# A change to a kernel

A Trainium2 kernel in raw Bass. Each change is traced through the code before it is run; then its result is given, and at the end why.

## The inputs

From the reference program:

~~~python
D_MODEL = 1024
BATCH = 1
SEQ = 512
DEPTH = 1
EPS = 1e-6
N_SUB = 3
D_FF = 2816
CHUNK = 64
HG_HEADS = 4
HG_DK = 128
HG_DV = 128
HG_QK = HG_HEADS * HG_DK
HG_WIDTH = HG_HEADS * HG_DV
GLA_HEADS = 4
GLA_DK = 64
GLA_DV = 128
GLA_K = GLA_HEADS * GLA_DK
GLA_V = GLA_HEADS * GLA_DV
GLA_RANK = 16
GLA_NORMALIZER = 16.0
IN_SPLITS = (HG_QK, HG_QK, HG_WIDTH, HG_WIDTH,
             GLA_K, GLA_K, GLA_V, GLA_V, GLA_RANK,
             D_MODEL, D_MODEL)
IN_WIDTH = sum(IN_SPLITS)
IN_OFFSETS = tuple(int(o) for o in np.cumsum(IN_SPLITS)[:-1])
kernel_name = 'hybrid_hgrn2_gla_macaron_adaln'
_drawn_inputs = setup_inputs
def setup_inputs(seed: int = 0) -> dict:
    key = jax.random.key(seed)
    ks = jax.random.split(key, 20)
    D = D_MODEL
    def w(k, shape, fan_in, s=1.0):
        return jax.random.normal(k, shape, jnp.float32) * (s * fan_in ** -0.5)
    return {
        'x': jax.random.normal(ks[0], (BATCH, SEQ, D), jnp.float32),
        'c': jax.random.normal(ks[1], (BATCH, D), jnp.float32),
        'w_ada': w(ks[2], (DEPTH, D, N_SUB * 3 * D), D, 0.5),
        'b_ada': 0.02 * jax.random.normal(ks[3], (DEPTH, N_SUB * 3 * D), jnp.float32),
        'norm_gains': 1.0 + 0.02 * jax.random.normal(ks[4], (DEPTH, N_SUB, D), jnp.float32),
        'ffn1_w_in': w(ks[5], (DEPTH, D, 2 * D_FF), D),
        'ffn1_w_down': w(ks[6], (DEPTH, D_FF, D), D_FF),
        'w_in_mix': w(ks[7], (DEPTH, D, IN_WIDTH), D),
        'w_gk_up': w(ks[8], (DEPTH, GLA_RANK, GLA_K), GLA_RANK),
        'b_gk_up': 0.1 * jax.random.normal(ks[9], (DEPTH, GLA_K), jnp.float32),
        'lb_logits': 0.5 * jax.random.normal(ks[10], (DEPTH + 1, HG_QK), jnp.float32),
        'hg_norm': 1.0 + 0.02 * jax.random.normal(ks[11], (DEPTH, HG_DV), jnp.float32),
        'gla_norm': 1.0 + 0.02 * jax.random.normal(ks[12], (DEPTH, GLA_DV), jnp.float32),
        'w_up_hg': w(ks[13], (DEPTH, HG_WIDTH, D), HG_WIDTH),
        'w_up_gla': w(ks[14], (DEPTH, GLA_V, D), GLA_V),
        'w_out': w(ks[15], (DEPTH, D, D), D),
        'ffn2_w_in': w(ks[16], (DEPTH, D, 2 * D_FF), D),
        'ffn2_w_down': w(ks[17], (DEPTH, D_FF, D), D_FF),
        'final_norm': 1.0 + 0.02 * jax.random.normal(ks[18], (D,), jnp.float32),
    }
def setup_inputs(seed=0):
    import zlib
    import numpy as np
    out = dict(_drawn_inputs(seed))
    spreads = {}
    factors = {'b_ada': 3.137,
     'norm_gains': 8.0,
     'b_gk_up': 8.0,
     'lb_logits': 8.0,
     'hg_norm': 8.0,
     'gla_norm': 8.0,
     'final_norm': 2.906}
    for name, (base, spread) in spreads.items():
        noise = np.random.default_rng([zlib.crc32(name.encode()), seed]).standard_normal(out[name].shape)
        drawn = base * np.exp(spread * noise) if base else spread * noise
        out[name] = __import__('jax').numpy.asarray(drawn.astype(out[name].dtype))
    for name, factor in factors.items():
        out[name] = (out[name] * factor).astype(out[name].dtype)
    return out
~~~

## The kernel

This version passes the check below. Parts that the changes do not touch are left out, as marked.

~~~python
from contextlib import ExitStack
import concourse.bass as bass
from concourse import mybir
def trunk_program(nc, x, c, w_ada, b_ada, norm_gains, ffn1_w_in, ffn1_w_down, w_in_mix, w_gk_up, b_gk_up,
                  lb_logits, hg_norm, gla_norm, w_up_hg, w_up_gla, w_out, ffn2_w_in, ffn2_w_down,
                  final_norm, out):
    F32, F32R, BF16, I8 = mybir.dt.float32, mybir.dt.float32r, mybir.dt.bfloat16, mybir.dt.int8
    ACT, ALU = mybir.ActivationFunctionType, mybir.AluOpType
    ds = bass.ds
    P = 128
    T = x.shape[1]
    D = x.shape[2]
    DB = D // P
    TT = T // P
    FF = ffn1_w_down.shape[1]
    FB = FF // P
    CW = 256
    NP = FF // CW
    CHUNK = 64
# ... lines 20 to 22 left out
    UNIT = DB * CW
# ... lines 24 to 37 left out
    N_OUT = N_END + 12
    N_F2IN = N_OUT + 3
    N_F2DOWN = N_F2IN + 2 * NP
    mix_at = {}
    for j, (kind, _, half) in enumerate(MIX):
# ... lines 43 to 45 left out
    with ctx:
        def sb(name, shape, dt=F32):
            return ctx.enter_context(nc.sbuf_tensor(name, shape, dt))
        def sem(name):
            return ctx.enter_context(nc.semaphore(name))
        X = sb("X", [P, DB, T])
        RAW = [sb(f"RAW{s}", [P, UNIT]) for s in range(2)]
        WH = [sb(f"WH{s}", [P, UNIT], F32R) for s in range(2)]
        WL = [sb(f"WL{s}", [P, UNIT], F32R) for s in range(2)]
        S = sb("S", [P, T])
        PT = sb("PT", [P, 124])
        PST = sb("PST", [124, P])
        MOD = sb("MOD", [P, 9 * DB])
        AV = sb("AV", [P, 4, DB])
        GATE = sb("GATE", [P, 3, DB])
        COND = sb("COND", [P, DB])
        IDENT = sb("IDENT", [P, P])
        ONES = sb("ONES", [P, P])
        MASKF = sb("MASKF", [P, 64])
        MASK = sb("MASK", [P, 6, 64], I8)
        MASKD = sb("MASKD", [P, P], I8)
# ... lines 67 to 72 stand in the diff
        LBD = sb("LBD", [P, HEADS])
        GT = sb("GT", [P, 2, NC])
        FT = sb("FT", [P, 2, NC])
        GKW = sb("GKW", [RANK, 256])
        H_BYTES = DB * T * 4
        ARENA = 106496
        arena = sb("arena", [P, (ARENA + 2 * H_BYTES) // 4])
        base = arena_offset(nc, arena)
        def place(name, shape, offset, dt=F32):
            return nc.alloc_sbuf_tensor_at(name, shape, dt, offset=base + offset)
        HO = ARENA
        HH = place("HH", [P, DB, T], HO, F32R)
        HL = place("HL", [P, DB, T], HO + H_BYTES, F32R)
        OUTT = place("OUTT", [P, TT, D], HO)
        UH = place("UH", [P, FB, T], 0, F32R)
        UL = place("UL", [P, FB, T], FB * T * 4, F32R)
        NT = 2 * FB * T * 4 - 8192
        TN = place("TN", [P, 2, T], NT)
        HFULL = place("HFULL", [P, 2, T], NT + 4096)
# ... lines 92 to 97 stand in the diff
        LWL = [place("LWL0", [P, LAST_K[0], CW], HO + H_BYTES + 5 * 2048, F32R),
               place("LWL1", [P, LAST_K[1], CW], HO + H_BYTES + 4 * 2048, F32R)]
        ADAW = [place(f"ADAW{s}", [P, 2, AW], 94208 + 4096 * s) for s in range(2)]
        YF = [place(f"YF{s}", [P, T], 94208 + 2048 * s) for s in range(2)]
        ACC = place("ACC", [P, AW], 102400)
        ADA0 = place("ADA0", [P, 2, DB, 2, AW], 0)
        XST = place("XST", [P, TT, D], 65536)
        ACC0 = [place("ACC0a", [P, 2 * AW], NT), place("ACC0b", [P, 2 * AW], 2 * FB * T * 4)]
# ... lines 106 to 129 left out
        PS = ctx.enter_context(nc.psum_tensor("PS", [P, 8, 512], F32))
        PC_C, PC_BADA, PC_GAIN, PC_FINAL, PC_HGN, PC_GLN, PC_BGK, PC_LB = 0, 8, 80, 104, 112, 113, 114, 116
        raw_in = [sem("raw_in0"), sem("raw_in1")]
        unit_hi = sem("unit_hi")
        unit_lo = sem("unit_lo")
        unit_done = sem("unit_done")
# ... lines 136 to 160 left out
        av_ready, t_ready = sem("av_ready"), sem("t_ready")
        h_hi, h_lo = sem("h_hi"), sem("h_lo")
        silu_done, umul_done = sem("silu_done"), sem("umul_done")
        u_hi, u_lo = sem("u_hi"), sem("u_lo")
# ... lines 165 to 177 left out
        n_done, rs_ln, rs_ready = sem("n_done"), sem("rs_ln"), sem("rs_ready")
        yf_ready, y_hi, y_lo = sem("yf_ready"), sem("y_hi"), sem("y_lo")
        sig_done, merge = sem("sig_done"), sem("merge")
        m_hi, m_lo = sem("m_hi"), sem("m_lo")
        fin_y, fin_t, fin_ev = sem("fin_y"), sem("fin_t"), sem("fin_ev")
# ... lines 183 to 188 stand in the diff
            return n % 2
        def raw_value(n):
            ups = sum(1 for q in range(4) if N_END + 3 * q + 2 <= n and slot(N_END + 3 * q + 2) == slot(n))
            return 16 * (n // 2 + 1 + ups)
        def blocks(ap, size):
            return ap.rearrange("p (n b) -> p n b", b=size)
        PREPS = [dict(q=QHG[:, h, :], k=KHG[:, h, :], c=CHG[:, h, :]) for h in range(HEADS)] + \
                [dict(q=QGL[:, g, :], k=KGL[:, g, :], c=CGL[:, g, :]) for g in range(2)]
# ... lines 197 to 213 left out
        ORDER = ("E0 E1 a0 b0 E2 V0 A0 E3 a1 Q0 b1 T0 E4 U0 V1 A1 Q1 E5 T1 a2 U1 b2 E6 V2 A2 E7 Q2 a3 T2 b3 U2 E8 "
                 "V3 G0 G1 A3 E9 Q3 a4 T3 E10 b4 U3 V4 A4 E11 E12 Q4 V5 A5 a5 T4 b5 U4 Q5 E13 V6 T5 A6 U5 E14 Q6 "
                 "V7 T6 A7 U6 S0 Q7 T7 U7").split()
        X0_BANK = (0, 1, 2, 4, 5, 7, 4, 5)
        HT = T // 2
        SACC_LAST = (None, 9, 19)
        PE_TERMS = ((1,), ())
        TN0_BANK = (4, 5, 7, 2)
        def half_t(th):
# ... lines 223 to 228 stand in the diff
        for src in (c.rearrange("a (n p) -> (a n) p", p=P), b_ada.rearrange("a (n p) -> (a n) p", p=P),
                    norm_gains[0].rearrange("g (n p) -> (g n) p", p=P), final_norm.rearrange("(n p) -> n p", p=P),
                    hg_norm, gla_norm, b_gk_up.rearrange("a (n p) -> (a n) p", p=P),
                    lb_logits.rearrange("a (n p) -> (a n) p", p=P)):
            small.append((PST[row:row + src.shape[0], :], src))
            row += src.shape[0]
        block = ctx.enter_context(nc.Block())
        @block.sync
        def _(sp):
            def load(n, nslot, dst_cols, src, wait=None):
                if wait is not None:
                    sp.wait_ge(unit_lo, wait)
                sp.dma_start(dst_cols, src).then_inc(raw_in[nslot], 16)
# ... lines 242 to 264 left out
            for n, col in ((0, 0), (1, FF)):
                sp.dma_start(raw(n)[:, KH:DB, :], cols(w1, col, KH, KH)).then_inc(raw_in[n], 16)
# ... lines 267 to 333 left out
        def _(pool):
# ... lines 335 to 340 left out
            def done(ins):
# ... lines 342 to 389 left out
        def _(pe):
            mm = nc.tensor.matmul
            def weights(n, width=CW):
                hi = WH[slot(n)][:, :].rearrange("p (k c) -> p k c", c=width)
                lo = WL[slot(n)][:, :].rearrange("p (k c) -> p k c", c=width)
                return hi, lo
            def three(ps, whi, wlo, ahi, alo, start, stop):
                mm(ps, whi, ahi, start=start, stop=False)
                mm(ps, whi, alo, start=False, stop=False)
                return mm(ps, wlo, ahi, start=False, stop=stop)
            def unit(n, value, banks, ahi, alo, kb0=0, nk=DB, first=True, last=True, wait_h=None,
                     width=CW, before=None):
                pe.wait_ge(unit_lo, value)
                whi, wlo = weights(n, width)
# ... lines 404 to 414 left out
            def unit_x(n, value, banks, ahi, alo, kb0=0, nk=DB, first=True):
                pe.wait_ge(unit_lo, value)
                whi, wlo = weights(n)
# ... lines 418 to 423 left out
            def unit_v(n, banks, before):
                pe.wait_ge(unit_lo, n + 1)
                whi, wlo = weights(n)
                for t in range(TT):
                    ps = PS[:, banks[t // 2], (t % 2) * CW:(t % 2 + 1) * CW]
# ... lines 429 to 451 left out
            def half_sum(g, th):
                ps = PS[:, 7 - th, half_t(th)]
# ... lines 454 to 462 left out
            def first_units(n0, banks, g):
                for th in range(2):
                    for u in range(2):
                        n = n0 + u
                        pe.wait_ge(unit_lo, n + 1)
                        whi, wlo = weights(n)
# ... lines 469 to 534 left out
            def first_pair():
                for n in range(2):
                    pe.wait_ge(low_lo, n + 1)
                    whi, wlo = weights(n)
# ... lines 539 to 559 left out
                for n in range(2):
                    pe.wait_ge(unit_lo, n + 1)
                    whi, wlo = weights(n)
# ... lines 563 to 568 left out
                    ins.then_inc(unit_done, 1)
            def swiglu_in(base_n, which, with_ada, first=0):
                with pe.Fori(first, NP) as i:
                    for half in range(2):
                        n = base_n + half
                        if half == 0:
                            pe.wait_ge(silu_done, 1 + NP * which + i)
                        else:
                            pe.wait_ge(umul_done, 1 + NP * which + i)
                        unit(n, 2 * i + n + 1, (2 * half, 2 * half + 1), HH, HL, wait_h=0 if half == 0 and first == 0 else None,
                             before=ada_reduce_at(5, 3 * DB + DB * i, 2 + i) if with_ada and half == 0 else None)
            def down_pair(n0, q, value0, x_value, which, after_first=None):
# ... lines 581 to 586 stand in the diff
                    if piece == 2 and q == 1:
                        unit_x(n0 + piece, value0 + piece, banks, UH, UL, kb0, nk, first=False)
                    else:
                        unit(n0 + piece, value0 + piece, banks, UH, UL, kb0, nk, first=piece == 0, last=piece == 2)
                    if piece == 0 and after_first is not None:
                        after_first()
            first_pair()
            for half in range(2):
                n = N_F1IN + half
                pe.wait_ge(silu_done if half == 0 else umul_done, 2)
                unit(n, n + 3, (2 * half, 2 * half + 1), HH, HL)
            swiglu_in(N_F1IN, 0, True, first=2)
            pe.wait_ge(u_lo, NP)
            pe.wait_ge(u_hi, NP - 1)
            pe.wait_ge(silu_done, 1 + NP)
# ... lines 602 to 607 left out
            for piece in range(2):
                n = N_F1DOWN + 9 + piece
                pe.wait_ge(unit_lo, n + 1)
                whi, wlo = weights(n)
# ... lines 612 to 618 left out
                ins.then_inc(unit_done, 1)
# ... lines 620 to 622 left out
            def score_levels(a, g):
                p, r = prep_of(a), rows_of(a)
                bank = 4 + g % 2
# ... lines 626 to 717 left out
            for pair in range(DB // 2):
# ... lines 719 to 730 left out
                pe.wait_ge(unit_lo, n + 3)
                whi, wlo = weights(n + 2)
# ... lines 733 to 738 left out
                ins.then_inc(unit_done, 1)
# ... lines 740 to 744 left out
            for pair in range(3):
                n = N_OUT + pair
                pe.wait_ge(xready, 18 + 2 * pair - 2)
                if pair == 1:
                    ada_reduce(DB * (NP + 7), NP + 6)
                    unit_x(n, n + 1, (2, 3), MH, ML)
                else:
# ... lines 752 to 761 stand in the diff
                    for b in (b0, b0 + 1):
                        pe.wait_ge(fin_y, b + 1)
                        if b >= 2:
                            pe.wait_ge(fin_ev, b - 1)
                        for t in range(TT):
# ... lines 767 to 794 left out
            for piece in range(3):
                n = N_F2DOWN + 9 + piece
                pe.wait_ge(unit_lo, n + 1)
                whi, wlo = weights(n)
# ... lines 799 to 811 left out
                if piece < 2:
                    ins.then_inc(unit_done, 1)
# ... lines 814 to 817 left out
        def _(act):
# ... lines 819 to 827 left out
            def split_hi(n, raw_val, done_val=None, size=UNIT):
                act.wait_ge(raw_in[slot(n)], raw_val)
                if done_val is not None:
                    act.wait_ge(unit_done, done_val)
                A(WH[slot(n)][:, 0:size], RAW[slot(n)][:, 0:size], ACT.Copy).then_inc(unit_hi, 1)
            def down_size(piece):
                return (UNIT, UNIT, (FB - 16) * CW)[piece]
            def square(b, x_val, sq_free, ap=None):
                act.wait_ge(xready, x_val)
                act.wait_ge(sacc, sq_free)
                A(SG[:, b % 2, :], ap, ACT.Square).then_inc(sq_ready, 1)
            def rms(g):
                act.wait_ge(ssq_done, g + 1)
                A(RMS[:, :], PS[:, 7, :], ACT.Ln, bias=EPST[:, 0:1], scale=1.0 / D).then_inc(x_ln, 1)
                act.wait_ge(x_ln, g + 1)
                A(RMS[:, :], RMS[:, :], ACT.Exp, scale=-0.5).then_inc(x_rms, 1)
            def half_rms(g, th):
                done = 2 * g + th
                act.wait_ge(ssq_done, done)
                A(RMS[:, half_t(th)], PS[:, 7 - th, half_t(th)], ACT.Ln, bias=EPST[:, 0:1], scale=1.0 / D).then_inc(x_ln, 1)
                act.wait_ge(x_ln, done)
                A(RMS[:, half_t(th)], RMS[:, half_t(th)], ACT.Exp, scale=-0.5).then_inc(x_rms, 1)
            def half_square(b, th, x_val):
                act.wait_ge(xready, x_val)
                A(SG[:, b % 2, half_t(th)], X[:, b, half_t(th)], ACT.Square).then_inc(sq_ready, 1)
            def half_block(g, th, b):
                if th == 0 and b == (5 if g == 1 else 4):
# ... lines 855 to 861 stand in the diff
                    act.wait_ge(raw_in[slot(n)], raw_value(n))
                    act.wait_ge(unit_done, n - 1)
                half = UNIT // 2
                cut = slice(part * half, (part + 1) * half)
                A(WH[slot(n)][:, cut], RAW[slot(n)][:, cut], ACT.Copy).then_inc(unit_hi if part else next_half, 1)
# ... lines 867 to 889 left out
            def last_split_hi(e):
                act.wait_ge(last_in, 16 * (e + 1))
                A(LWH[e][:, :, :], LRAW[e][:, :, :], ACT.Copy).then_inc(last_hi, 1)
            def norm_blocks(g):
                act.wait_ge(av_ready, g + 1)
                for b in range(DB):
                    act.wait_ge(t_ready, DB * g + b + 1)
# ... lines 897 to 901 left out
                    A(HH[:, b, :], TN[:, b % 2, :], ACT.Identity, bias=sh, scale=a).then_inc(h_hi, 1)
# ... lines 903 to 911 left out
            A(COND[:, :], PT[:, PC_C:PC_C + DB], ACT.Silu).then_inc(cond_ready, 1)
# ... lines 913 to 970 left out
            def swiglu_in(base_n, which):
                with act.Fori(0, NP) as i:
                    n = base_n
                    act.wait_ge(unit_done, 2 * i + n + 1)
                    act.wait_ge(u_lo, 1 + NP * which + i)
                    A(SG[:, :, :], PS[:, 0:2, :], ACT.Silu).then_inc(silu_done, 1)
                    split_hi(n + 2, 16 * i + raw_value(n + 2), 2 * i + n + 1)
                    split_hi(n + 3, 16 * i + raw_value(n + 3), 2 * i + n + 2)
                    act.wait_ge(umul_done, 1 + NP * which + i + 1)
                    A(UH[:, ds(2 * i, 2), :], SG[:, :, :], ACT.Copy).then_inc(u_hi, 1)
# ... lines 981 to 1017 left out
            def evacuate(j):
# ... lines 1019 to 1023 left out
                ps = PS[:, mix_banks(j)[0]:mix_banks(j)[0] + 2, :]
# ... lines 1025 to 1093 left out
            def decay_gla(g):
# ... lines 1095 to 1098 left out
                A(S[:, :], PS[:, 6 + g, :], ACT.Abs, bias=PT[:, PC_BGK + g:PC_BGK + g + 1]).then_inc(gk_abs, 1)
                act.wait_ge(gk_abs, g + 1)
                self_wait(A(S[:, :], S[:, :], ACT.Exp, scale=-1.0))
                A(S[:, :], S[:, :], ACT.Ln, bias=ONES[:, 0:1]).then_inc(gk_ln, 1)
# ... lines 1103 to 1124 left out
            for pair in range(DB // 2):
# ... lines 1126 to 1134 left out
                A(MH[:, 2 * pair:2 * pair + 2, :], RG[0][:, :, :], ACT.Copy).then_inc(m_hi, 1)
            tables[0] = "sigmoid"
            exp_ln_tables()
            for pair in range(3):
                n = N_OUT + pair
                for b in (2 * pair, 2 * pair + 1):
                    square(b, 18 + b + 1, 19 + b, X[:, b, :])
                if pair < 2:
                    split_hi(n + 2, raw_value(n + 2), n + 1)
                if pair == 0:
# ... lines 1145 to 1151 stand in the diff
            n = N_F2DOWN + 9
            split_hi(n + 2, raw_value(n + 2), n + 1, down_size(2))
            final_copy(4)
            final_copy(5)
            def tail_r(th):
                two = R4[:, 2 * th:2 * th + 2]
                act.wait_ge(ssq_done, 6 + th)
                A(two, PS[:, 2 + th, 0:2], ACT.Ln, bias=EPST[:, 0:1], scale=1.0 / D).then_inc(fin_ln, 1)
                act.wait_ge(fin_ln, 1 + th)
                A(two, two, ACT.Exp, scale=-0.5).then_inc(fin_r, 1)
            def tail_scale(th):
                t = 2 * th
                act.wait_ge(fin_r, 1 + th)
                A(OUTT[:, t, 0:6 * P], OUTT[:, t, 0:6 * P], ACT.Copy, scale=R4[:, t:t + 1]).then_inc(fin_a, 1)
                act.wait_ge(fin_t, 8 + 2 * th)
                A(OUTT[:, t, 6 * P:D], PS[:, TAIL_BANK[th][0], 0:2 * P], ACT.Copy, scale=R4[:, t:t + 1]).then_inc(fin_a, 1)
# ... lines 1168 to 1179 left out
        def _(dve):
# ... lines 1181 to 1186 left out
            def split_lo(n, value, done_val=None, size=UNIT):
                if done_val is not None:
                    dve.wait_ge(unit_done, done_val)
                dve.wait_ge(unit_hi, value)
                s = slot(n)
                V.tensor_tensor(WL[s][:, 0:size], RAW[s][:, 0:size], WH[s][:, 0:size].bitcast(F32), ALU.subtract)\
                    .then_inc(unit_lo, 1)
            def add_square(b, sq_val, acc_val):
                dve.wait_ge(sq_ready, sq_val)
                dve.wait_ge(sacc, acc_val)
                V.tensor_tensor(S[:, :], S[:, :], SG[:, b % 2, :], ALU.add).then_inc(sacc, 1)
            def clear_s():
                V.memset(S[:, :], 0.0).then_inc(sacc, 1)
            def normalise(g):
                dve.wait_ge(x_rms, g + 1)
                def lo(b):
                    if b == 0:
                        dve.wait_ge(av_ready, g + 1)
                        dve.wait_ge(t_ready, DB * g + 1)
                        self_wait(V.tensor_scalar(HFULL[:, 0, :], TN[:, 0, :], AV[:, g, 0:1],
                                                  MOD[:, 3 * DB * g:3 * DB * g + 1], ALU.mult, ALU.add))
                    dve.wait_ge(h_hi, DB * g + b + 1)
                    V.tensor_tensor(HL[:, b, :], HFULL[:, b % 2, :], HH[:, b, :].bitcast(F32), ALU.subtract).then_inc(h_lo, 1)
                for b in range(DB):
                    if b >= 2:
                        dve.wait_ge(h_hi, DB * g + b - 1)
                    V.tensor_tensor(TN[:, b % 2, :], X[:, b, :], RMS[:, :], ALU.mult).then_inc(t_ready, 1)
                    if b:
                        lo(b - 1)
                lo(DB - 1)
# ... lines 1217 to 1232 stand in the diff
                V.tensor_tensor(LWL[e][:, :, :], LRAW[e][:, :, :], LWH[e][:, :, :].bitcast(F32), ALU.subtract)\
                    .then_inc(last_lo, 1)
            def next_lo(n, part):
                half = UNIT // 2
                cut = slice(part * half, (part + 1) * half)
                if part == 0:
                    dve.wait_ge(unit_done, n - 1)
                    dve.wait_ge(next_half, 1 if n == N_MIX + 1 else 2)
                else:
                    dve.wait_ge(unit_hi, n + 1)
                ins = V.tensor_tensor(WL[slot(n)][:, cut], RAW[slot(n)][:, cut], WH[slot(n)][:, cut].bitcast(F32), ALU.subtract)
                if part:
                    ins.then_inc(unit_lo, 1)
            def half_add_square(b, th, sq_val, acc_val):
                dve.wait_ge(sq_ready, sq_val)
                dve.wait_ge(sacc, acc_val)
                V.tensor_tensor(S[:, half_t(th)], S[:, half_t(th)], SG[:, b % 2, half_t(th)], ALU.add).then_inc(sacc, 1)
# ... lines 1250 to 1277 left out
            def scale_vector(g):
                V.scalar_tensor_tensor(AV[:, g, :], MOD[:, 3 * DB * g + DB:3 * DB * g + 2 * DB], 1.0,
                                       PT[:, PC_GAIN + DB * g:PC_GAIN + DB * (g + 1)], ALU.add, ALU.mult).then_inc(av_ready, 1)
# ... lines 1281 to 1379 left out
            def swiglu_step(base_n, which, i, bias, piece):
                n = base_n
                split_lo(n + 2, 2 * i + n + 3, 2 * i + n + 1)
                if bias:
                    add_ada_bias(i, 2)
                if piece:
                    ada_piece(i + 3, 32 * i - 32, DB * i + 3 * DB)
                dve.wait_ge(silu_done, 1 + NP * which + i + 1)
                dve.wait_ge(unit_done, 2 * i + n + 2)
                V.tensor_tensor(SG[:, :, :], SG[:, :, :], PS[:, 2:4, :], ALU.mult).then_inc(umul_done, 1)
                split_lo(n + 3, 2 * i + n + 4, 2 * i + n + 2)
                dve.wait_ge(u_hi, NP * which + i + 1)
                V.tensor_tensor(UL[:, ds(2 * i, 2), :], SG[:, :, :], UH[:, ds(2 * i, 2), :].bitcast(F32),
                                ALU.subtract).then_inc(u_lo, 1)
# ... lines 1394 to 1404 left out
            def down(base_n, i, gate, sq0, sacc0, half0, last=False, ada=False, qs=(0, 1)):
                for q in qs:
                    for piece in range(3):
# ... lines 1408 to 1417 left out
                        if not (last and q == 1 and piece >= 1):
                            nxt = (piece + 2) % 3
                            size = (FB - 16) * CW if nxt == 2 and not (q == 1 and piece > 0) else UNIT
                            split_lo(n + 2, 6 * i + n + 3, 6 * i + n + 1, size)
                        if ada and piece == 0:
                            done = NP + 3 + 2 * i + q
# ... lines 1424 to 1439 left out
            def decays(p):
# ... lines 1441 to 1454 left out
                t1 = cc.rearrange("p (n b) -> p n b", b=CHUNK)[:, :, CHUNK - 1]
# ... lines 1456 to 1489 left out
            def copy_near(a):
                for g in range(3):
                    dve.wait_ge(score_done, 6 * a + g + 1)
                    for j in range(2):
# ... lines 1494 to 1496 left out
                        ps = PS[:, 4 + g % 2, 256 * j:256 * (j + 1)].rearrange("p (i n h) -> p i n h", i=TT, h=h)
# ... lines 1498 to 1551 left out
            for pair in range(DB // 2):
                for b in range(3):
# ... lines 1554 to 1556 left out
                    if b == 2:
                        dve.wait_ge(unit_done, n + 1)
                        dve.wait_ge(sig_done, 1 + 2 * pair + 2)
                        for br in range(2):
                            V.tensor_tensor(RG[br][:, :, :], RG[br][:, :, :], PS[:, 4 + 2 * br:6 + 2 * br, :],
                                            ALU.mult).then_inc(merge, 1)
                        dve.wait_ge(merge, 1 + 3 * pair + 2)
                        V.tensor_tensor(RG[0][:, :, :], RG[0][:, :, :], RG[1][:, :, :], ALU.add).then_inc(merge, 1)
# ... lines 1565 to 1567 left out
                V.tensor_tensor(ML[:, 2 * pair:2 * pair + 2, :], RG[0][:, :, :],
                                MH[:, 2 * pair:2 * pair + 2, :].bitcast(F32), ALU.subtract).then_inc(m_lo, 1)
            clear_s()
            scale_vector(2)
            for pair in range(3):
                n = N_OUT + pair
                for m in range(2):
# ... lines 1575 to 1577 left out
                    else:
                        dve.wait_ge(unit_done, n + 1)
# ... lines 1580 to 1584 left out
                        add_square(b, 18 + b + 1, 20 + b)
                if pair < 2:
                    split_lo(n + 2, n + 3, n + 1)
                if pair == 0:
                    last_split_lo(1)
                if pair == 1:
# ... lines 1591 to 1599 stand in the diff
            n = N_F2DOWN + 9
            split_lo(n + 2, n + 3, n + 1, (FB - 16) * CW)
            def tail_add(b, th):
                V.scalar_tensor_tensor(X[:, b, half_t(th)], PS[:, FIN_BANK[th][b - 6], half_t(th)], GATE[:, 2, b:b + 1],
                                       X[:, b, half_t(th)], ALU.mult, ALU.add).then_inc(xready, 1)
            def tail_gain(b, th):
                dve.wait_ge(xready, 28 + b + 1 + 2 * th)
                V.tensor_scalar(YF[b % 2][:, half_t(th)], X[:, b, half_t(th)], PT[:, PC_FINAL + b:PC_FINAL + b + 1], None,
                                ALU.mult).then_inc(fin_y, 1)
            def tail_square(th):
                dve.wait_ge(sq_ready, 28 + 7 + 2 * th)
                dve.wait_ge(sacc, 30 + 6 + th)
                V.tensor_tensor(S[:, half_t(th)], S[:, half_t(th)], SG[:, 0, half_t(th)], ALU.add).then_inc(sacc, 1)
            def tail_scale(th):
                t = 2 * th + 1
                dve.wait_ge(fin_r, 1 + th)
                V.tensor_scalar(OUTT[:, t, 0:6 * P], OUTT[:, t, 0:6 * P], R4[:, t:t + 1], None, ALU.mult).then_inc(fin_v, 1)
# ... lines 1617 to 1657 left out
~~~

## The check

Each version is built for the chip and then run in the instruction-level simulator with its race detector on. The run must end, and the outputs must be finite and agree with the reference within bounds. A version can fail by a data race, a semaphore race, a deadlock, NaN or inf, wrong values, a read of memory that it has not written, or a refusal by the build. The simulator fills memory that was never written with NaN and refuses most reads of bytes that still belong to an earlier tile. The race detector takes semaphore waits and drains, with what follows from them, as order. Queue order serves between TensorE's matmuls and transposes, except in the row-tile case below; on another engine it does not order a compute instruction's write after an earlier compute instruction's read, whatever the distance. It also counts as data races, when nothing orders them, two engines on one PSUM bank and 32-partition quadrant, reads included; two matmuls from different row tiles of one tiling mode into one bank and quadrant; and two Pool instructions in which different Q7 cores both read or both write the same 16 partitions, the cores being counted from each operand's start partition. A wait on an engine's compute instruction covers its earlier compute instructions. Most reads of SBUF or PSUM bytes last written under another tensor's name are refused, padding included.

## Change 1, to the kernel above

~~~diff
--- before.py
+++ after.py
@@ -67,6 +67,7 @@
         RST = sb("RST", [P, T], BF16)
         R4 = sb("R4", [P, TT])
         SS = sb("SS", [P, TT])
+        SHD = sb("SHD", [P, DB // 2])
         EPST = sb("EPST", [P, 1])
         LB = sb("LB", [P, HEADS])
         OML = sb("OML", [P, HEADS])
@@ -92,6 +93,14 @@
         SG = place("SG", [P, 2, T], 2 * FB * T * 4)
         RMS = place("RMS", [P, T], 104448)
         TNH = place("TNH", [P, 4, T // 2], 94208)
+        UF = place("UF", [P, FB, T], FB * T * 4)
+        UF_FROM = 5
+        TN3 = place("TN3", [P, DB, T], 4096)
+        TS = place("TS", [P, 4, 4, T // 2], 69632)
+        TH = place("TH", [P, 3, 4, T // 2], 2 * UF_FROM * T * 4, F32R)
+        TL = place("TL", [P, 3, 4, T // 2], 2 * UF_FROM * T * 4 + 12288, F32R)
+        SW = place("SW", [P, 4, 4 * P], 98304)
+        P5 = place("P5", [P, 2, T // 2], 94208)
         LAST_K = (FB - 16, DB)
         LRAW = [place("LRAW0", [P, LAST_K[0], CW], HO + 2 * 2048), place("LRAW1", [P, LAST_K[1], CW], HO)]
         LWH = [place("LWH0", [P, LAST_K[0], CW], HO + 5 * 2048, F32R), place("LWH1", [P, LAST_K[1], CW], HO + 4 * 2048, F32R)]
@@ -183,6 +192,10 @@
         fin_v, fin_a = sem("fin_v"), sem("fin_a")
         fin_ln, fin_r = sem("fin_ln"), sem("fin_r")
         out_dma = sem("out_dma")
+        shift_diff, t_made = sem("shift_diff"), sem("t_made")
+        tok_hi, tok_lo = sem("tok_hi"), sem("tok_lo")
+        s_made, op_hi, op_lo = sem("s_made"), sem("op_hi"), sem("op_lo")
+        prod, seed_b, p5_out, seed_c, c22 = sem("prod"), sem("seed_b"), sem("p5_out"), sem("seed_c"), sem("c22")
         dve_self, act_self = sem("dve_self"), sem("act_self")
         LEVELS = [64, 32, 16, 8, 4, 2]
         def slot(n):
@@ -223,6 +236,15 @@
             return slice(th * HT, (th + 1) * HT)
         TAIL_BANK = ((4, 5), (0, 1))
         FIN_BANK = ((2, 3), (6, 7))
+        ROW = slice(HT, T)
+        SEVEN_FROM = 2
+        OP = dict(a11=(1, 0), a12=(1, 1), s1=(1, 2), s2=(1, 3), s3=(0, 0), s4=(0, 1), a22=((0, 2), (0, 3)))
+        def quarter_of(ap, kh, th):
+            return ap[:, 4 * kh:4 * kh + 4, th * HT:(th + 1) * HT]
+        def unit_of(i, half):
+            return 2 * i + half + N_F2IN
+        def seven(i, half):
+            return 2 * i + half - 2 * SEVEN_FROM
         def mix_banks(j):
             return (2, 3) if j % 2 == 0 else (0, 1)
         small, row = [], 0
@@ -581,6 +603,9 @@
                 banks = (2 * q, 2 * q + 1)
                 pe.wait_ge(xready, x_value)
                 for piece, (kb0, nk) in enumerate(((0, 8), (8, 8), (16, FB - 16))):
+                    if piece == 1 and which == 1:
+                        pe.wait_ge(u_lo, 1 + NP + 8)
+                        pe.wait_ge(u_hi, NP + 8)
                     if piece == 2:
                         pe.wait_ge(u_lo, 1 + NP * (which + 1))
                         pe.wait_ge(u_hi, NP * (which + 1))
@@ -752,10 +777,58 @@
                     unit(n, n + 1, (0, 1), MH, ML, before=merged if pair == 0 else None)
             pe.wait_ge(xready, 18 + 2 * 3 - 2)
             last_unit(1, MH, ML, 0, True, (1, 0, 6))
+            def second_pair():
+                for half in range(2):
+                    n = unit_of(1, half)
+                    pe.wait_ge(unit_lo, n + 1)
+                    whi, wlo = weights(n)
+                    for k in range(DB):
+                        for m in range(2):
+                            bank = 4 + 2 * half + m
+                            w = slice(m * P, (m + 1) * P)
+                            ins = three(PS[:, bank, :], whi[:, k, w], wlo[:, k, w], HH[:, k, :], HL[:, k, :], k == 0,
+                                        k == DB - 1)
+                    ins.then_inc(unit_done, 1)
+            def product(bank, op, bhi, blo, start, signal):
+                place_in, at_ = op
+                for k in range(4):
+                    w = slice(4 * P * at_ + P * k, 4 * P * at_ + P * (k + 1))
+                    hi, lo = WH[place_in][:, w], WL[place_in][:, w]
+                    for j, (wt, at_tokens) in enumerate(((hi, bhi), (hi, blo), (lo, bhi))):
+                        ins = mm(PS[:, bank, ROW], wt, at_tokens[:, k, :], start=start and k == 0 and j == 0,
+                                 stop=k == 3 and j == 2, skip_group_check=True)
+                ins.then_inc(signal, 1)
+            def seven_products(i, half):
+                u = seven(i, half)
+                c11, c12, c21, c22_ = (4 * half + j for j in range(4))
+                b11, b21, b22 = ((quarter_of(HH, kh, th), quarter_of(HL, kh, th)) for kh, th in ((0, 0), (1, 0), (1, 1)))
+                t1, t2, t4 = ((TH[:, j, :, :], TL[:, j, :, :]) for j in range(3))
+                t3 = quarter_of(HH, 0, 1), quarter_of(HL, 0, 1)
+                if half == 0:
+                    pe.wait_ge(silu_done, 1 + NP + i)
+                else:
+                    pe.wait_ge(umul_done, 1 + NP + i)
+                pe.wait_ge(op_lo, 3 * u + 2)
+                product(c11, OP["a11"], *b11, True, prod)
+                product(c22_, OP["s1"], *t1, True, prod)
+                pe.wait_ge(seed_b, u + 1)
+                product(c21, OP["s2"], *t2, False, prod)
+                product(c11, OP["a12"], *b21, False, prod)
+                pe.wait_ge(op_lo, 3 * u + 3)
+                pe.wait_ge(seed_c, u + 1)
+                product(c21, OP["s3"], *t3, False, prod)
+                product(c12, OP["s4"], *b22, False, prod)
+                pe.wait_ge(unit_lo, unit_of(i, half) + 1)
+                pe.wait_ge(c22, u + 1)
+                product(c21, OP["a22"][half], *t4, False, unit_done)
             first_units(N_F2IN, ((0, 1), (2, 3)), 2)
-            swiglu_in(N_F2IN, 1, False, first=1)
-            pe.wait_ge(u_lo, 2 * NP)
-            pe.wait_ge(u_hi, 2 * NP - 1)
+            second_pair()
+            pe.wait_ge(tok_lo, 4)
+            with pe.Fori(SEVEN_FROM, NP) as i:
+                for half in range(2):
+                    seven_products(i, half)
+            pe.wait_ge(u_lo, 1 + NP + UF_FROM)
+            pe.wait_ge(u_hi, NP + UF_FROM)
             pe.wait_ge(silu_done, 1 + 2 * NP)
             def untranspose(b0):
                 def go():
@@ -855,7 +928,8 @@
                     act.wait_ge(last_done, g)
                 j = DB * th + b
                 act.wait_ge(t_ready, DB + 2 * DB * (g - 1) + j + 1)
-                A(HH[:, b, half_t(th)], TNH[:, j % 4, :], ACT.Identity, bias=MOD[:, 3 * DB * g + b:3 * DB * g + b + 1])\
+                normed = TNH[:, j % 4, :] if g == 1 else TN3[:, b, half_t(th)]
+                A(HH[:, b, half_t(th)], normed, ACT.Identity, bias=MOD[:, 3 * DB * g + b:3 * DB * g + b + 1])\
                     .then_inc(h_hi, 1)
             def next_hi(n, part):
                 if part == 0:
@@ -1145,7 +1219,112 @@
                     last_split_hi(1)
             last_blocks(2, 18, 19, N_F2IN + 1)
             silu_tables()
-            swiglu_in(N_F2IN, 1)
+            def token_hi(j):
+                act.wait_ge(t_made, (1, 5, 9, 13)[j])
+                if j == 1:
+                    act.wait_ge(unit_done, unit_of(1, 1) + 1)
+                A(quarter_of(HH, 0, 1) if j == 1 else TH[:, (0, None, 1, 2)[j], :, :], TS[:, j, :, :], ACT.Copy)\
+                    .then_inc(tok_hi, 1)
+            def silu(i, ps):
+                n = unit_of(i, 0)
+                act.wait_ge(unit_done, n + 1)
+                act.wait_ge(umul_done, 1 + NP + i)
+                if isinstance(i, int):
+                    act.wait_ge(u_lo, 1 + NP + min(i, UF_FROM))
+                else:
+                    act.wait_ge(u_lo, 1 + NP + UF_FROM)
+                A(SG[:, :, :], ps, ACT.Silu).then_inc(silu_done, 1)
+            def u_high(i):
+                act.wait_ge(umul_done, 1 + NP + i + 1)
+                A(UH[:, ds(2 * i, 2), :], SG[:, :, :], ACT.Copy).then_inc(u_hi, 1)
+            def low_columns(n):
+                return RAW[slot(n)][:, :].rearrange("p (k c) -> p k c", c=CW)[:, :, 0:P]
+            def last_quarter(n):
+                return RAW[slot(n)][:, :].rearrange("p (k c) -> p k c", c=CW)[:, 4:8, P:CW]
+            def operand(tiles, op):
+                return tiles[op[0]][:, 4 * P * op[1]:4 * P * (op[1] + 1)]
+            def sums_hi(u, j, freed):
+                act.wait_ge(s_made, 4 * u + 3 + j)
+                act.wait_ge(*freed)
+                A(WH[1 - j][:, 8 * P * (1 - j):8 * P * (2 - j)], SW[:, 2 * j:2 * j + 2, :].rearrange("p s c -> p (s c)"),
+                  ACT.Copy).then_inc(op_hi, 1)
+            def columns_hi(n, raw_val, freed):
+                act.wait_ge(raw_in[slot(n)], raw_val)
+                act.wait_ge(*freed)
+                A(WH[1][:, 0:8 * P].rearrange("p (k c) -> p k c", c=P), low_columns(n), ACT.Copy).then_inc(op_hi, 1)
+            def last_quarter_hi(n, raw_val, half, freed):
+                act.wait_ge(raw_in[slot(n)], raw_val)
+                act.wait_ge(*freed)
+                A(operand(WH, OP["a22"][half]).rearrange("p (k c) -> p k c", c=P), last_quarter(n), ACT.Copy)\
+                    .then_inc(unit_hi, 1)
+            def seed_p6(i, half):
+                u = seven(i, half)
+                act.wait_ge(prod, 6 * u + 1)
+                A(PS[:, 4 * half + 2, ROW], PS[:, 4 * half, ROW], ACT.Copy).then_inc(seed_b, 1)
+            def keep_p5(i, half):
+                u = seven(i, half)
+                act.wait_ge(prod, 6 * u + 2)
+                A(P5[:, half, :], PS[:, 4 * half + 3, ROW], ACT.Copy).then_inc(p5_out, 1)
+            def raw_due(i, half):
+                return 16 * i + raw_value(N_F2IN + half)
+            def seven_ahead(i, half):
+                u, nxt = seven(i, half), (i, 1) if half == 0 else (i + 1, 0)
+                due = raw_due(*nxt)
+                n = N_F2IN + nxt[1]
+                last_quarter_hi(n, due, nxt[1], (unit_done, unit_of(i, half) - 1))
+                sums_hi(u + 1, 0, (prod, 6 * u + 3))
+                columns_hi(n, due, (prod, 6 * u + 4))
+                sums_hi(u + 1, 1, (prod, 6 * u + 6))
+            act.wait_ge(unit_done, unit_of(0, 0) + 1)
+            act.wait_ge(u_lo, 1 + NP)
+            A(SG[:, :, :], PS[:, 0:2, :], ACT.Silu).then_inc(silu_done, 1)
+            split_hi(unit_of(1, 0), raw_value(unit_of(1, 0)), unit_of(0, 0) + 1)
+            token_hi(0)
+            split_hi(unit_of(1, 1), raw_value(unit_of(1, 1)), unit_of(0, 1) + 1)
+            u_high(0)
+            token_hi(2)
+            token_hi(3)
+            silu(1, PS[:, 4:6, :])
+            first7 = unit_of(SEVEN_FROM, 0)
+            sums_hi(0, 0, (unit_done, unit_of(1, 0) + 1))
+            columns_hi(first7, raw_value(first7), (unit_done, unit_of(1, 0) + 1))
+            token_hi(1)
+            seed_p6(2, 0)
+            keep_p5(2, 0)
+            sums_hi(0, 1, (unit_done, unit_of(1, 1) + 1))
+            last_quarter_hi(first7, raw_value(first7), 0, (unit_done, unit_of(1, 1) + 1))
+            u_high(1)
+            seven_ahead(2, 0)
+            def gate_and_up(i, split, ahead=True):
+                seed_p6(i, 0)
+                keep_p5(i, 0)
+                if split:
+                    u_high(i - 1)
+                seven_ahead(i, 0)
+                up_part(i, ahead)
+            def up_part(i, ahead=True):
+                seed_p6(i, 1)
+                keep_p5(i, 1)
+                silu(i, PS[:, 0:4, ROW])
+                if ahead:
+                    seven_ahead(i, 1)
+            up_part(2)
+            with act.Fori(3, UF_FROM + 1) as i:
+                gate_and_up(i, True)
+            with act.Fori(UF_FROM + 1, NP - 1) as i:
+                gate_and_up(i, False)
+            gate_and_up(NP - 1, False, ahead=False)
+            last7 = seven(NP - 1, 1)
+            n = N_F2DOWN
+            act.wait_ge(raw_in[slot(n)], raw_value(n))
+            act.wait_ge(prod, 6 * last7 + 3)
+            A(WH[slot(n)][:, UNIT // 2:UNIT], RAW[slot(n)][:, UNIT // 2:UNIT], ACT.Copy).then_inc(op_hi, 1)
+            act.wait_ge(prod, 6 * last7 + 4)
+            A(WH[slot(n)][:, 0:UNIT // 2], RAW[slot(n)][:, 0:UNIT // 2], ACT.Copy).then_inc(unit_hi, 1)
+            split_hi(n + 1, raw_value(n + 1), n)
+            for i in range(UF_FROM, NP):
+                act.wait_ge(umul_done, 1 + NP + i + 1)
+                A(UH[:, 2 * i:2 * i + 2, :], UF[:, 2 * i:2 * i + 2, :], ACT.Copy).then_inc(u_hi, 1)
             down(N_F2DOWN, 0, 28, 29, final=True)
             exp_ln_tables()
             down(N_F2DOWN, 1, 28, 29, final=True, qs=(0,))
@@ -1217,16 +1396,18 @@
             def half_add(b, th, gate):
                 V.scalar_tensor_tensor(X[:, b, half_t(th)], PS[:, b - 4 + 2 * th, half_t(th)], GATE[:, gate, b:b + 1],
                                        X[:, b, half_t(th)], ALU.mult, ALU.add).then_inc(xready, 1)
+            def normed(g, th, b):
+                return TNH[:, (DB * th + b) % 4, :] if g == 1 else TN3[:, b, half_t(th)]
             def half_norm(g, th, b):
                 j = DB * th + b
-                if j >= 4:
+                if g == 1 and j >= 4:
                     dve.wait_ge(h_lo, DB + 2 * DB * (g - 1) + j - 3)
-                V.scalar_tensor_tensor(TNH[:, j % 4, :], X[:, b, half_t(th)], AV[:, g, b:b + 1], RMS[:, half_t(th)],
+                V.scalar_tensor_tensor(normed(g, th, b), X[:, b, half_t(th)], AV[:, g, b:b + 1], RMS[:, half_t(th)],
                                        ALU.mult, ALU.mult).then_inc(t_ready, 1)
             def half_lo(g, th, b):
                 j = DB * th + b
                 dve.wait_ge(h_hi, DB + 2 * DB * (g - 1) + j + 1)
-                V.scalar_tensor_tensor(HL[:, b, half_t(th)], TNH[:, j % 4, :], MOD[:, 3 * DB * g + b:3 * DB * g + b + 1],
+                V.scalar_tensor_tensor(HL[:, b, half_t(th)], normed(g, th, b), MOD[:, 3 * DB * g + b:3 * DB * g + b + 1],
                                        HH[:, b, half_t(th)].bitcast(F32), ALU.add, ALU.subtract).then_inc(h_lo, 1)
             def last_split_lo(e):
                 dve.wait_ge(last_hi, e + 1)
@@ -1591,9 +1772,154 @@
                     add_ada_bias(0, NP + 6)
                     dve.wait_ge(mod_ready, NP + 7)
                     self_wait(V.tensor_scalar(GATE[:, 2, :], MOD[:, 8 * DB:9 * DB], 0.5, None, ALU.mult))
+            sh3 = MOD[:, 6 * DB:7 * DB]
+            V.tensor_tensor(SHD[:, :], sh3[:, 4:8], sh3[:, 0:4], ALU.subtract).then_inc(shift_diff, 1)
             last_blocks(2, 1, 19, N_F2IN + 1)
-            with dve.Fori(0, NP) as i:
-                swiglu_step(N_F2IN, 1, i, False, False)
+            def token_sums():
+                dve.wait_ge(t_ready, 5 * DB)
+                dve.wait_ge(shift_diff, 1)
+                n11, n12, n21, n22 = (quarter_of(TN3, kh, th) for kh, th in ((0, 0), (0, 1), (1, 0), (1, 1)))
+                V.tensor_tensor(TS[:, 0, :, :], n12, n11, ALU.subtract).then_inc(t_made, 1)
+                for k in range(4):
+                    V.scalar_tensor_tensor(TS[:, 1, k, :], n22[:, k, :], SHD[:, k:k + 1], n12[:, k, :], ALU.add, ALU.subtract)\
+                        .then_inc(t_made, 1)
+                for k in range(4):
+                    dve.wait_ge(t_made, 2 + k)
+                    V.scalar_tensor_tensor(TS[:, 2, k, :], n11[:, k, :], sh3[:, k:k + 1], TS[:, 1, k, :], ALU.add, ALU.add)\
+                        .then_inc(t_made, 1)
+                for k in range(4):
+                    dve.wait_ge(t_made, 6 + k)
+                    V.scalar_tensor_tensor(TS[:, 3, k, :], n21[:, k, :], sh3[:, 4 + k:5 + k], TS[:, 2, k, :], ALU.add,
+                                           ALU.subtract).then_inc(t_made, 1)
+            def token_lo(j, done):
+                dve.wait_ge(tok_hi, done)
+                hi = quarter_of(HH, 0, 1) if j == 1 else TH[:, (0, None, 1, 2)[j], :, :]
+                lo = quarter_of(HL, 0, 1) if j == 1 else TL[:, (0, None, 1, 2)[j], :, :]
+                V.tensor_tensor(lo, TS[:, j, :, :], hi.bitcast(F32), ALU.subtract).then_inc(tok_lo, 1)
+            def up_times_gate(i, ps, to):
+                n = unit_of(i, 1)
+                dve.wait_ge(silu_done, 1 + NP + i + 1)
+                dve.wait_ge(unit_done, n + 1)
+                V.tensor_tensor(to, SG[:, :, :], ps, ALU.mult).then_inc(umul_done, 1)
+            def u_low(i):
+                dve.wait_ge(u_hi, NP + i + 1)
+                V.tensor_tensor(UL[:, ds(2 * i, 2), :], SG[:, :, :], UH[:, ds(2 * i, 2), :].bitcast(F32),
+                                ALU.subtract).then_inc(u_lo, 1)
+            def low_columns(n):
+                return RAW[slot(n)][:, :].rearrange("p (k c) -> p k c", c=CW)[:, :, 0:P]
+            def last_quarter(n):
+                return RAW[slot(n)][:, :].rearrange("p (k c) -> p k c", c=CW)[:, 4:8, P:CW]
+            def weight_sums(n, u, raw_val, after=True):
+                quarters = RAW[slot(n)][:, :].rearrange("p (h k m c) -> p h m k c", h=2, m=2, c=P)
+                a11, a12, a21, a22 = quarters[:, 0, 0], quarters[:, 1, 0], quarters[:, 0, 1], quarters[:, 1, 1]
+                s1, s2, s3, s4 = (SW[:, j, :].rearrange("p (k c) -> p k c", c=P) for j in range(4))
+                dve.wait_ge(raw_in[slot(n)], raw_val)
+                if after:
+                    dve.wait_ge(op_lo, 3 * u - 2)
+                V.tensor_tensor(s1, a21, a22, ALU.add).then_inc(s_made, 1)
+                if after:
+                    dve.wait_ge(op_lo, 3 * u)
+                V.tensor_tensor(s3, a11, a21, ALU.subtract).then_inc(s_made, 1)
+                dve.wait_ge(s_made, 4 * u + 1)
+                V.tensor_tensor(s2, s1, a11, ALU.subtract).then_inc(s_made, 1)
+                dve.wait_ge(s_made, 4 * u + 3)
+                V.tensor_tensor(s4, a12, s2, ALU.subtract).then_inc(s_made, 1)
+            def sums_lo(u, j):
+                dve.wait_ge(op_hi, 3 * u + 1 + 2 * j)
+                w = slice(8 * P * (1 - j), 8 * P * (2 - j))
+                V.tensor_tensor(WL[1 - j][:, w], SW[:, 2 * j:2 * j + 2, :].rearrange("p s c -> p (s c)"),
+                                WH[1 - j][:, w].bitcast(F32), ALU.subtract).then_inc(op_lo, 1)
+            def columns_lo(n, u):
+                dve.wait_ge(op_hi, 3 * u + 2)
+                hi, lo = (tiles[1][:, 0:8 * P].rearrange("p (k c) -> p k c", c=P) for tiles in (WH, WL))
+                V.tensor_tensor(lo, low_columns(n), hi.bitcast(F32), ALU.subtract).then_inc(op_lo, 1)
+            def last_quarter_lo(n, half, value):
+                dve.wait_ge(unit_hi, value)
+                place_in, at_ = OP["a22"][half]
+                hi, lo = (tiles[place_in][:, 4 * P * at_:4 * P * (at_ + 1)].rearrange("p (k c) -> p k c", c=P)
+                          for tiles in (WH, WL))
+                V.tensor_tensor(lo, last_quarter(n), hi.bitcast(F32), ALU.subtract).then_inc(unit_lo, 1)
+            def seed_p5(i, half):
+                u = seven(i, half)
+                dve.wait_ge(prod, 6 * u + 3)
+                dve.wait_ge(p5_out, u + 1)
+                V.tensor_tensor(PS[:, 4 * half + 1, ROW], P5[:, half, :], PS[:, 4 * half + 2, ROW], ALU.add)\
+                    .then_inc(seed_c, 1)
+            def close_c22(i, half):
+                u = seven(i, half)
+                dve.wait_ge(prod, 6 * u + 5)
+                V.tensor_tensor(PS[:, 4 * half + 3, ROW], P5[:, half, :], PS[:, 4 * half + 2, ROW], ALU.add)\
+                    .then_inc(c22, 1)
+            def raw_due(i, half):
+                return 16 * i + raw_value(N_F2IN + half)
+            def seven_window(i, half, late_sums=False, split=False):
+                u, nxt = seven(i, half), (i, 1) if half == 0 else (i + 1, 0)
+                n = N_F2IN + nxt[1]
+                if not late_sums:
+                    weight_sums(n, u + 1, raw_due(*nxt))
+                seed_p5(i, half)
+                if late_sums:
+                    weight_sums(n, u + 1, raw_due(*nxt))
+                sums_lo(u + 1, 0)
+                close_c22(i, half)
+                columns_lo(n, u + 1)
+                last_quarter_lo(n, nxt[1], unit_of(*nxt) + 1)
+                if split:
+                    u_low(i - 1)
+                sums_lo(u + 1, 1)
+            token_sums()
+            split_lo(unit_of(1, 0), unit_of(1, 0) + 1, unit_of(0, 0) + 1)
+            up_times_gate(0, PS[:, 2:4, :], SG[:, :, :])
+            split_lo(unit_of(1, 1), unit_of(1, 1) + 1, unit_of(0, 1) + 1)
+            u_low(0)
+            first7 = unit_of(SEVEN_FROM, 0)
+            weight_sums(first7, 0, raw_value(first7), after=False)
+            token_lo(0, 1)
+            token_lo(2, 2)
+            token_lo(3, 3)
+            sums_lo(0, 0)
+            columns_lo(first7, 0)
+            up_times_gate(1, PS[:, 6:8, :], SG[:, :, :])
+            token_lo(1, 4)
+            sums_lo(0, 1)
+            last_quarter_lo(first7, 0, first7 + 1)
+            seven_window(2, 0, late_sums=True, split=True)
+            seven_window(2, 1)
+            def up_quarters():
+                return PS[:, 4:8, ROW]
+            def in_quarters(ap):
+                return ap.rearrange("p m (t c) -> p (m t) c", c=HT)
+            def times_gate(i, to):
+                n = unit_of(i, 1)
+                dve.wait_ge(silu_done, 1 + NP + i + 1)
+                dve.wait_ge(unit_done, n + 1)
+                V.tensor_tensor(in_quarters(to), in_quarters(SG[:, :, :]), up_quarters(), ALU.mult).then_inc(umul_done, 1)
+            with dve.Fori(3, UF_FROM + 1) as i:
+                times_gate(i - 1, SG[:, :, :])
+                seven_window(i, 0, split=True)
+                seven_window(i, 1)
+            with dve.Fori(UF_FROM + 1, NP - 1) as i:
+                times_gate(i - 1, UF[:, ds(2 * i - 2, 2), :])
+                seven_window(i, 0)
+                seven_window(i, 1)
+            times_gate(NP - 2, UF[:, 2 * NP - 4:2 * NP - 2, :])
+            seven_window(NP - 1, 0)
+            last7 = seven(NP - 1, 1)
+            n = N_F2DOWN
+            seed_p5(NP - 1, 1)
+            dve.wait_ge(op_hi, 3 * last7 + 4)
+            V.tensor_tensor(WL[slot(n)][:, UNIT // 2:UNIT], RAW[slot(n)][:, UNIT // 2:UNIT],
+                            WH[slot(n)][:, UNIT // 2:UNIT].bitcast(F32), ALU.subtract).then_inc(op_lo, 1)
+            close_c22(NP - 1, 1)
+            dve.wait_ge(unit_hi, n + 1)
+            V.tensor_tensor(WL[slot(n)][:, 0:UNIT // 2], RAW[slot(n)][:, 0:UNIT // 2],
+                            WH[slot(n)][:, 0:UNIT // 2].bitcast(F32), ALU.subtract).then_inc(unit_lo, 1)
+            times_gate(NP - 1, UF[:, 2 * NP - 2:2 * NP, :])
+            split_lo(n + 1, n + 2, n)
+            for i in range(UF_FROM, NP):
+                dve.wait_ge(u_hi, NP + i + 1)
+                V.tensor_tensor(UL[:, 2 * i:2 * i + 2, :], UF[:, 2 * i:2 * i + 2, :], UH[:, 2 * i:2 * i + 2, :].bitcast(F32),
+                                ALU.subtract).then_inc(u_lo, 1)
             clear_s()
             down(N_F2DOWN, 0, 2, 28, 30, 2)
             down(N_F2DOWN, 1, 2, 28, 30, 2, qs=(0,))
~~~

### Trace

1. Hunks, in order.
- Tensor SHD [P,4].
- Placements UF, TN3, TS, TH, TL, SW, P5 in the arena.
- Thirteen new semaphores.
- ROW = columns 256:512, the OP table, and index helpers.
- PE `down_pair`: an added u_lo/u_hi wait at piece 1.
- PE: `second_pair` on banks 4–7, `product`, `seven_products`, and a Fori over 2..NP−1, with end waits.
- ACT: `half_block` reads TN3 when g=2. `swiglu_in(N_F2IN, 1)` is replaced by token splits, seeds, P5 copies, silu, and Foris 3..5 and 6..9.
- DVE: `half_norm`/`half_lo` use TN3; then SHD, token and weight sums, seeds, and Foris 3..5 and 6..9.

2. Bytes. FB·T·4 = 22·512·4 = 45056. UH is 0–45056, UL and UF 45056–90112, SG 90112–94208. TN3 is 4096–20480, TH 20480–32768, TL 32768–45056, TS 69632–86016. P5 is 94208–96256 and SW 98304–106496. UH for pair i starts at 4096·i, so pairs 5..10 lie on TH/TL; those products go to UF until the products are over. UF pair 6 starts at 69632, on TS, but is written only by `times_gate(6)`, long after the token splits. SW's fourth part starts at 104448, on RMS; `dve.wait_ge(t_ready, 5 * DB)` covers the DVE reads of RMS, since 8+16+16 = 40. MH and ML have their placements in omitted lines, so TN3's overlap with them cannot be judged.

3. Is the algebra right? s1=a21+a22, s2=s1−a11, s3=a11−a21, s4=a12−s2. TS0=b12−b11, TS1=b22−b12 (SHD supplies the shift difference), TS2=b11+b22−b12, TS3=b21−TS2. Bank c11 gets a11·b11+a12·b21. c21 is seeded with P1, then adds s2·t2, s3·t3 and a22·TS3, which is C21. c12 is P5 + (P1+P6) + s4·b22, which is C12. c22 is P5+P1+P6+P7. All four are right. T3 overwrites b12 in HH only after `act.wait_ge(unit_done, unit_of(1, 1) + 1)`.

4. Do matmuls without start add to the seeds? The Trainium skill's PSUM page says VectorE and ScalarE writes leave the has_written bits alone, and that a matmul without first_mm adds where the bit is set. Banks 4–7 are written whole by `second_pair`, so ROW's bits are set in 5 and 6. Banks 0–3 are filled by `first_units`, th=1 last, and ROW is that half; the inner lines are omitted, but a written half leaves its columns set. Products into c12 and c21 never pass start=True, so the bits stay.

5. Bank sharing within unit u. `seed_p6` reads c11 after prod 6u+1 while PE writes c22. PE returns to c11 only past `pe.wait_ge(seed_b, u + 1)`. `keep_p5` reads c22 at 6u+2. `seed_p5` reads c21 at 6u+3, while PE can only be on c11; the s3 product waits seed_c. `close_c22` reads c21 at 6u+5 while PE writes c12, and the last c21 product waits c22. P5[half] is rewritten two units later, past that c22 wait. No conflict appears here.

6. Operands. `A(SG[:, :, :], ps, ACT.Silu)` with `PS[:, 0:4, ROW]` pairs [P,4,256] with [P,2,512], while DVE reshapes through `in_quarters`. Counts are equal and row-major order agrees. Whether the builder demands equal shapes is not visible, so this remains a small risk for H.

7. Counters of the second SwiGLU. The old code waited u_lo ≥ 1+NP+i before silu i, and the down step still waits `1 + NP * (which + 1)` = 23 with NP=11. So the count at entry is 1+11 = 12, and each of the 11 pairs adds one. `u_low(j)` brings it to 12+j+1.

8. First trips. ACT's silu(0) waits 12, met. DVE `u_low(0)` gives 13. `silu(1, ...)` has an int i and waits 12+min(1,5)=13, met. `seven_window(2, 0, late_sums=True, split=True)` issues u_low(1), giving 14. `up_part(2)` calls silu with int 2 and waits 14, met. All of these go through the `isinstance(i, int)` branch.

9. Trip i=3 of `with act.Fori(3, UF_FROM + 1) as i: gate_and_up(i, True)`. Is i an int here? A `with` body is traced once for trips 3, 4 and 5, so i is a runtime value, as its use in `ds(2 * i, 2)` and in wait values shows. The else branch is emitted: `act.wait_ge(u_lo, 1 + NP + UF_FROM)`, which is 12+5 = 17 on every trip. What has u_lo reached? DVE trip 3 runs `times_gate(2, SG)`, then `seven_window(3, 0, split=True)` with u_low(2), giving 15. ACT needs 17 to issue silu(3).

10. Who could supply 16 and 17? u_low(3) stands in DVE trip 4, after `times_gate(3, ...)`, whose first wait is silu_done ≥ 1+NP+4, the increment of silu(3) itself. It also waits `u_hi` NP+4, raised by ACT's `u_high(3)` in ACT trip 4, behind the blocked silu(3). u_low(4) is a further trip on. ACT waits for DVE, DVE waits for silu(3) on ACT, and PE at i=4, half 0 waits `silu_done, 1 + NP + i` on the same increment. The cycle is closed.

11. Could another increment of u_lo help? Printed ones in this phase are `u_low` and the closing UF loop, and the latter follows everything on DVE. If the entry count were higher by two, the old waits of 1+NP+i and the down step's 23 would pass before their data, which the passing version excludes. For the second Fori (6..9) the value 17 would suit, since pairs from 5 on leave SG through UF; for trips 3 and 4 it is too high.

12. Does anything fail sooner? SHD's inputs follow `dve.wait_ge(mod_ready, NP+7)` and its reader waits shift_diff. SW reuse: s1, s2 wait op_lo 3u−2 and s3, s4 wait 3u, each the low split that last read them. Pair 2's RAW loads depend on omitted SP lines. The end waits in `down_pair`, u_lo 1+NP+8 for pairs 0..7 before k blocks 8–15, are consistent.

13. Weighing. The constant wait for 17 at silu(3), with u_lo held at 15, blocks on every schedule, ahead of any output. A hidden TN3 overlap or a shape refusal in the silu call is only possible. The forecast is a hang in the second SwiGLU at pair 3.

Verdict before the run: it deadlocks (chance of passing: 4 in 100).

### Result

The version deadlocked.

~~~text
DeadlockException: Deadlock detected!
simulate(): machine quiescent with 31 timeline(s) still parked — deadlock:
  core 0 I-4657: parked on SemWait { wait: SyncWait { sync_type: semaphore, id: 219, ant_name: Some("c22"), wait_mode: sem_ge_reg, wait_value: None, wait_reg: Some("PE_tmp_4598") }, receive_overhead_ns: 29 }
  core 0 I-6298: parked on SemWait { wait: SyncWait { sync_type: semaphore, id: 169, ant_name: Some("u_lo"), wait_mode: sem_ge_imm, wait_value: Some(17), wait_reg: None }, receive_overhead_ns: 8 }
  core 0 I-8033: parked on SemWait { wait: SyncWait { sync_type: semaphore, id: 213, ant_name: Some("op_hi"), wait_mode: sem_ge_reg, wait_value: None, wait_reg: Some("DVE_tmp_8030") }, receive_overhead_ns: 7 }
  core 0 I-8349: parked on SemWait { wait: SyncWait { sync_type: semaphore, id: 96, ant
~~~

## Trying a fix

Steps 9 and 10 found it: the parked wait for 17 on `u_lo` (I-6298) is `silu(3)`'s, with the count at 15. DVE's `op_hi` and PE's `c22` waits follow behind `seven_ahead(3, 1)`. The message is cut. The first loop needs `1 + NP + i`; only the second suits 17.

~~~diff
--- before.py
+++ after.py
@@ -1226,12 +1226,9 @@
                 A(quarter_of(HH, 0, 1) if j == 1 else TH[:, (0, None, 1, 2)[j], :, :], TS[:, j, :, :], ACT.Copy)\
                     .then_inc(tok_hi, 1)
-            def silu(i, ps):
+            def silu(i, ps, lows):
                 n = unit_of(i, 0)
                 act.wait_ge(unit_done, n + 1)
                 act.wait_ge(umul_done, 1 + NP + i)
-                if isinstance(i, int):
-                    act.wait_ge(u_lo, 1 + NP + min(i, UF_FROM))
-                else:
-                    act.wait_ge(u_lo, 1 + NP + UF_FROM)
+                act.wait_ge(u_lo, 1 + NP + lows)
                 A(SG[:, :, :], ps, ACT.Silu).then_inc(silu_done, 1)
             def u_high(i):
@@ -1285,5 +1282,5 @@
             token_hi(2)
             token_hi(3)
-            silu(1, PS[:, 4:6, :])
+            silu(1, PS[:, 4:6, :], 1)
             first7 = unit_of(SEVEN_FROM, 0)
             sums_hi(0, 0, (unit_done, unit_of(1, 0) + 1))
@@ -1302,12 +1299,12 @@
                     u_high(i - 1)
                 seven_ahead(i, 0)
-                up_part(i, ahead)
-            def up_part(i, ahead=True):
+                up_part(i, i if split else UF_FROM, ahead)
+            def up_part(i, lows, ahead=True):
                 seed_p6(i, 1)
                 keep_p5(i, 1)
-                silu(i, PS[:, 0:4, ROW])
+                silu(i, PS[:, 0:4, ROW], lows)
                 if ahead:
                     seven_ahead(i, 1)
-            up_part(2)
+            up_part(2, 2)
             with act.Fori(3, UF_FROM + 1) as i:
                 gate_and_up(i, True)
~~~

Trips 3, 4 and 5 now wait for 15, 16 and 17, each supplied by `u_low(i - 1)` earlier in the same DVE trip, so SG is still protected. Pairs 6 to 10 keep 17, since their products leave SG through UF. Later increments of `u_lo` stay ordered behind these waits. The remaining risk is a fault the hang hid: the second loop, the handover to `N_F2DOWN`, or the seeded products' values. The printed counts there agree, so a pass is likely. Chance of passing: 87 in 100.

The patched version passed the check.

The pass bears out the rising bound in the first loop. It also shows that the handover and the seeded products' values hid no second fault that the check finds. That the second loop cannot use the rising bound comes from the code: after `u_low(4)` the next increment of `u_lo` stands behind all the products. The patched version was not run on a chip. The patch cures the fault. It adds no order beyond the reads of SG that it protects, and gives up no overlap or part of the change.

## Why change 1 failed

The rule comes from the code: a wait must not need an increment that stands behind it. Before the change, `swiglu_in` waited for `1 + NP * which + i`, a bound that rose with each trip and asked only for the previous pair's split. A chip would hang too, since the semaphore can never reach the constant; not run.

The trace in hindsight. The forecast was right, and steps 9 to 11 decided it.

Step 1, "Thirteen new semaphores": twelve are declared (4 + 3 + 5). Step 8, "All of these go through the `isinstance(i, int)` branch": only silu(1) and silu(2) do; the first is an inline ACT instruction waiting `1 + NP`. Step 12, "s1, s2 wait op_lo 3u−2": s2 is issued after s3's wait, so it stands behind 3u.

Step 10's cycle holds, but the engines stop sooner than the waits it names: at op_hi and c22 instead of silu_done.

The first result settled step 6's shape doubt, since that version built and reached simulation. Steps 2, 4 and 12 left doubts on omitted lines: the places of MH and ML, the inner lines of `first_units`, and the RAW loads. The patched version passed with all of these unchanged, so none of them is a fault that the check finds.

To carry over. When a helper that is called both with Python ints and with a Fori variable chooses its wait value by the argument's type, compute the emitted value for each trip and compare it with the increments that can arrive while that wait is still blocked, since a constant that fits the last trip can deadlock the earlier ones.
